# A change to a kernel

A Trainium2 kernel in raw Bass. Each change is traced through the code before it is run; then its result is given, and at the end why.

## The inputs

From the reference program:

~~~python
D_MODEL = 1024
BATCH = 1
SEQ = 256
DEPTH = 2
DEC_BATCH = 8
DEC_SEQ = 1
PAST_LEN = 2048
PAGE_SIZE = 128
N_MIX = 4
N_HEADS = 4
HEAD_DIM = 64
MIX_WIDTH = N_HEADS * HEAD_DIM
RWKV_W_RANK = 64
RWKV_A_RANK = 64
RWKV_G_RANK = 128
RWKV_COLS = 3 * MIX_WIDTH + RWKV_W_RANK + RWKV_A_RANK + RWKV_G_RANK
HGRN_COLS = 4 * MIX_WIDTH
RET_COLS = 4 * MIX_WIDTH
MLSTM_QK = 2 * MIX_WIDTH
MLSTM_COLS = 4 * MIX_WIDTH + 2 * N_HEADS
GATE_COLS = N_MIX * D_MODEL
IN_COLS = RWKV_COLS + HGRN_COLS + RET_COLS + MLSTM_COLS + GATE_COLS
MLSTM_CONV = 4
CHUNK = 64
RET_THETA = 10000.0
PEER_HEADS = 8
PEER_N_KEYS = 128
PEER_N_EXPERTS = PEER_N_KEYS * PEER_N_KEYS
PEER_TOPK = 16
PEER_QDIM = 128
PEER_QHALF = PEER_QDIM // 2
PEER_BLOCK = 256
NORM_EPS = 1e-6
RWKV_GN_EPS = 64e-5
HEAD_NORM_EPS = 1e-5
MASK_NEG = -1e30
LB_FLOOR = 1e-30
kernel_name = 'hybrid_rwkv7_hgrn2_retnet_mlstm_peer_step'
~~~

The reference program's inputs, by name, type and shape:

~~~text
x_prompt: float32 [1, 256, 1024]
x_sample: float32 [8, 1, 1024]
state_rwkv_shift: float32 [2, 8, 1024]
state_rwkv_S: float32 [2, 8, 4, 64, 64]
state_hgrn_S: float32 [2, 8, 4, 64, 64]
state_ret_S: float32 [2, 8, 4, 64, 64]
state_mlstm_conv: float32 [2, 8, 3, 512]
state_mlstm_C: float32 [2, 8, 4, 64, 64]
state_mlstm_n: float32 [2, 8, 4, 64]
state_mlstm_m: float32 [2, 8, 4]
ln1_g: float32 [2, 1024]
w_in: float32 [2, 1024, 8200]
rwkv_mu: float32 [2, 1024]
rwkv_w0: float32 [2, 256]
rwkv_w_up: float32 [2, 64, 256]
rwkv_a0: float32 [2, 256]
rwkv_a_up: float32 [2, 64, 256]
rwkv_g_up: float32 [2, 128, 256]
rwkv_k_k: float32 [2, 256]
rwkv_k_a: float32 [2, 256]
rwkv_r_k: float32 [2, 256]
rwkv_ln_g: float32 [2, 256]
rwkv_ln_b: float32 [2, 256]
hgrn_lb_logits: float32 [2, 256]
hgrn_norm_g: float32 [2, 256]
mlstm_conv_w: float32 [2, 4, 512]
mlstm_conv_b: float32 [2, 512]
mlstm_ig_b: float32 [2, 4]
mlstm_fg_b: float32 [2, 4]
mlstm_norm_g: float32 [2, 256]
w_branch: float32 [2, 4, 256, 1024]
w_out: float32 [2, 1024, 1024]
ln2_g: float32 [2, 1024]
peer_w_q: float32 [2, 1024, 1024]
peer_keys: float32 [2, 8, 2, 128, 64]
peer_u: float32 [2, 16384, 1024]
peer_v: float32 [2, 16384, 1024]
lnf_g: float32 [1024]
~~~

## The kernel

This version passes the check below. Parts that the changes do not touch are left out, as marked.

~~~python
from contextlib import ExitStack
import numpy as np
import concourse.bass as bass
from concourse import mybir
F32 = mybir.dt.float32
U32 = mybir.dt.uint32
ALU = mybir.AluOpType
ACT = mybir.ActivationFunctionType
AX_X = mybir.AxisListType.X
P = 128
D = 1024
KT = D // P
SEQ = 256
NS = 8
N = SEQ + NS
L = 2
H = 4
HD = 64
PR = H // 2
TT = SEQ // P
CH = 64
NCH = SEQ // CH
EXPERTS = 128 * 128
PH = 8
TOPK = 16
# ... lines 26 to 29 left out
N_BLOCKS = N_IN + 4 + 4 + 4
SUB = 16
NSUB = SEQ // SUB
SLOT = 8
# ... lines 34 to 42 stand in the diff
GROUPS = PH // GH
PER_GROUP = GH * TOPK // SLOT
ROUTED, ROUTED_SAMPLES = ((1, 2, 4, 5), (6, 7, 8, 9)), 3
ATT = SEQ + P
# ... lines 47 to 49 left out
HG, RW, RT, ML = 0, 8, 16, 24
# ... lines 51 to 57 left out
NVEC = 18
NGLA = 12
def constants():
    p = np.arange(P)
    head = p // HD
    t = {}
    t["ident"] = np.eye(P)
# ... lines 65 to 79 stand in the diff
    rel = [np.arange(SEQ)[None] - s, np.arange(P, SEQ)[None] - (s + P)]
    t["decay"] = np.concatenate([np.where(r >= 0, np.exp(lg[h] * np.maximum(r, 0)), 0.0) for h in range(H) for r in rel], 1)
    t["decay_end"] = np.stack([np.exp(lg[h] * (SEQ - 1 - (p + P * st))) for st in range(TT) for h in range(H)], 1)
    t["decay_chan"] = np.stack([np.exp(lg[2 * pr + head]) for pr in range(PR)], 1)
# ... lines 84 to 88 left out
    rot = np.zeros((P, P))
    for q in range(P):
        if q % HD < half:
            rot[q + half, q] = -1.0
        else:
            rot[q - half, q] = 1.0
    t["rot"] = rot
    t["channel"] = (p[:, None] % HD == np.arange(HD)[None]).astype(float)
# ... lines 97 to 103 stand in the diff
    t["samples"] = ((h_of[:, None] == np.repeat(np.arange(H), NS)[None]) & (b_of[:, None] == np.tile(np.arange(NS), H)[None]))
    t["group"] = (p[:, None] // 16 == np.arange(NS)[None]).astype(float)
    sel = np.zeros((P, H, P))
# ... lines 107 to 110 left out
    for pr in range(PR):
# ... lines 112 to 116 left out
    at, n = {}, 0
    for k, v in t.items():
        at[k] = (n, v.shape[1])
        n += v.shape[1]
    return np.concatenate([np.asarray(v, np.float32) for v in t.values()], 1).astype(np.float32), at, n
_, CONST_AT, NCONST = constants()
ARENA = 22352
def build(nc, A, O):
    with ExitStack() as ctx:
        def sb(name, shape, dt=F32):
            return ctx.enter_context(nc.sbuf_tensor(name, shape, dt))
# ... lines 128 to 134 left out
        const = sb("const", [P, NCONST])
# ... lines 136 to 143 left out
        st_n = sb("st_n", [P, 16])
        st_shift = sb("st_shift", [P, 8, NS])
        st_conv = sb("st_conv", [P, 4, NS, 3])
        m_old = sb("m_old", [4, NS])
        xn = sb("xn", [P, KT, N])
        ring = sb("ring", [P, 5, BLOCK])
# ... lines 150 to 156 stand in the diff
        small = sb("small", [P, 32])
        arena = sb("arena", [P, ARENA])
        ps = ctx.enter_context(nc.psum_tensor("ps", [P, 8, 512], F32))
        def C(name, n=None):
            a, w = CONST_AT[name]
            return const[:, a:a + (n or w)]
# ... lines 163 to 165 left out
        def carve(*shape, at=None, dt=F32):
            n = int(np.prod(shape))
            if at is None:
                at = top[0]
                top[0] += n
            assert at + n <= ARENA, (at, n)
            v = arena[:, at:at + n]
            if dt != F32:
                v = v.bitcast(dt)
            if len(shape) == 1:
                return v
            names = " ".join(f"d{i}" for i in range(len(shape)))
            return v.rearrange(f"p ({names}) -> p {names}", **{f"d{i}": s for i, s in enumerate(shape)})
        proj = carve(32, N)
        yy = carve(8, N)
# ... lines 181 to 183 left out
        emk = carve(PR, N)
        denk = carve(PR, N)
        sqs = carve(8, N, at=top[0])
# ... lines 187 to 208 stand in the diff
        att = carve(H, ATT)
        ktok = carve(TT, 256)
        sfin = carve(PR, P)
# ... lines 212 to 214 left out
        rows = carve(10, N)
# ... lines 216 to 278 left out
        def row(k):
            return ring[:, k, :] if k < 4 else low_rows[:, k - 4, :]
        for name in (
# ... lines 282 to 288 stand in the diff
                "sp_dfin sp_hfin sp_keys sp_out sp_par sp_rw sp_sr sp_svr sp_svw sp_sw ").split():
            sem(name)
        once = {name: sem(name, False) for name in ("sp_once", "pool_zero", "dve_lb", "act_lb")}
        def S(name):
            return once[name] if name in once else sems[name]
# ... lines 294 to 323 left out
        def bc(ap, k, shape):
            return ap.unsqueeze(k).to_broadcast(shape)
        @block.sync
        def _(e):
            e.dma_start(x[:, :, :], A["x"]).then_inc(S("sp_once"), 16)
            e.dma_start(const[:, :], A["const"]).then_inc(S("sp_once"), 16)
            e.dma_start(glob[:, :], A["glob"]).then_inc(S("sp_once"), 16)
            with e.Fori(0, L) as l:
                def lay(name):
                    return A[name][bass.ds(l, 1)]
                for dst, name in ((par[:, :], "par"), (wa_up[:, :], "wa_up"), (g_up[:, :], "g_up")):
                    e.dma_start(dst, lay(name).rearrange("a p c -> p (a c)")).then_inc(S("sp_par"), 16)
                e.dma_start(w_if[:, :, :].rearrange("p a b -> p (a b)"), lay("w_if").rearrange("a p c -> p (a c)")).then_inc(S("sp_par"), 16)
                for dst, name in ((st[:, :, :, :].rearrange("p a b c -> p (a b c)"), "st"), (st_n[:, :], "st_n"),
                                  (st_shift[:, :, :].rearrange("p a b -> p (a b)"), "st_shift"),
                                  (st_conv[:, :, :, :].rearrange("p a b c -> p (a b c)"), "st_conv"), (m_old[:, :], "m_old")):
                    e.dma_start(dst, lay(name).rearrange("a p c -> p (a c)")).then_inc(S("sp_par"), 16)
                def block_of(j, n):
                    take(e, w_free[j], 1)
                    e.dma_start(ring[:, j, :], A["w"][bass.ds(n, 1)].rearrange("a p c -> p (a c)")).then_inc(w_full[j], 16)
# ... lines 344 to 350 stand in the diff
                e.dma_start(O["scratch"][0:NGLA * NS, :], svt[0:NGLA * NS, :, :].rearrange("p a b -> p (a b)")).then_inc(S("sp_svw"), 16)
                e.dma_start(O["scratch"][NGLA * NS:NVEC * NS, :], svt2[0:(NVEC - NGLA) * NS, :, :].rearrange("p a b -> p (a b)")).then_inc(S("sp_svw"), 16)
                e.wait_ge(S("sp_svw"), 32)
                e.dma_start(gv[:, :, :], O["scratch"].rearrange("(v b) (q k) -> (b q) v k", v=NVEC, k=16)).then_inc(S("sp_svr"), 16)
                for n, v in enumerate((V_V, V_V + 1, V_V + 2, RW_V)):
                    src = O["scratch"][v * NS:(v + 1) * NS, :].rearrange("b (h c) -> (b h) c", c=HD)
                    e.dma_start(gvv[:, n, :], bc(src, 1, [32, 4, HD])).then_inc(S("sp_svr"), 16)
                e.wait_ge(S("dve_shift"), 1)
                e.dma_start(O["shift"][bass.ds(l, 1)].rearrange("a p c -> p (a c)"), out_shift[:, :, :].rearrange("p a b -> p (a b)")).then_inc(S("sp_out"), 16)
# ... lines 360 to 370 left out
                for name, src in (("conv", out_conv[:, :, :, :].rearrange("p a b c -> p (a b c)")), ("m", out_m[:, :]),
                                  ("st", st[:, :, :, :].rearrange("p a b c -> p (a b c)")), ("st_n", st_n[:, :])):
                    e.dma_start(O[name][bass.ds(l, 1)].rearrange("a p c -> p (a c)"), src).then_inc(S("sp_out"), 16)
                e.wait_ge(S("dve_x"), KT)
                e.dma_start(keys[:, :, :].rearrange("p a b -> p (a b)"), lay("keys").rearrange("a p c -> p (a c)")).then_inc(S("sp_keys"), 16)
                e.wait_ge(S("dve_route"), GROUPS - 1)
                e.dma_start(O["scratch_i"][:, :], eidx_s[0:NS * PH, :]).then_inc(S("sp_sw"), 16)
                e.dma_start(O["scratch_g"][:, :], gate_s[0:NS * PH, :]).then_inc(S("sp_sw"), 16)
                e.wait_ge(S("sp_sw"), 32)
                e.dma_start(es, O["scratch_i"].rearrange("r (g j) -> (r g) j", j=8).bitcast(U32)).then_inc(S("sp_sr"), 16)
                e.dma_start(gs, O["scratch_g"].rearrange("r (g j) -> (r g) j", j=8)).then_inc(S("sp_sr"), 16)
                e.wait_ge(S("sp_out"), 5 * 16)
                e.wait_ge(S("sp_rw"), 16)
# ... lines 384 to 395 left out
        def _(e):
            mm = e.matmul
            def bank(b, n=N, lo=0):
                return ps[:, b, lo:lo + n]
# ... lines 400 to 407 left out
            with e.Fori(0, L) as l:
                sum_squares(sqs, 1)
                e.wait_ge(S("dve_xn"), 1)
                def column_tile(t):
# ... lines 412 to 415 left out
                    for kt in range(KT):
                        at = b * D + kt * P
                        m = mm(bank(b), ring[:, j, at:at + P], xn[:, kt, :], start=kt == 0, stop=kt == KT - 1)
                    m.then_inc(bank_full[b], 1)
                nothing = C("zero", P)
# ... lines 421 to 426 left out
                for t in range(32):
# ... lines 428 to 450 left out
                    if t == 25:
                        mm(bank(6, 512), nothing, const[:, 0:512], start=True, stop=False, skip_group_check=True)
                        for c in range(1, NSUB):
                            e.wait_ge(S("dve_hs"), c)
                            for h in range(H):
                                pr, q = divmod(h, 2)
                                ch = slice(HD * q, HD * q + HD)
# ... lines 458 to 462 left out
                def gate_products(n, banks):
                    for g, kt in [next(products) for _ in range(n)]:
                        b, j = banks[g % 2], g // 2 % 4
                        if kt == 0:
                            if g % 2 == 0:
                                take(e, w_full[j], 16)
                            take(e, bank_free[b], 1)
                        at = (g % 2) * D + kt * P
                        m = mm(bank(b), ring[:, j, at:at + P], xn[:, kt, :], start=kt == 0, stop=kt == KT - 1)
                        if kt == KT - 1:
                            m.then_inc(bank_full[b], 1)
                def gate_tiles(n, banks=(2, 3)):
                    gate_products(n * KT, banks)
                def open_banks(*banks):
                    for b in banks:
                        e.sem_inc(bank_free[b], 1)
# ... lines 479 to 501 left out
                e.wait_ge(S("dve_kr"), 1)
                for n, src in enumerate((proj[:, RW + 4:RW + 6, :], al, kb)):
                    for tt in range(TT):
# ... lines 505 to 583 stand in the diff
                    for n, src in enumerate((v_tiles, k_tiles)):
                        for tt in range(TT):
                            for pr in range(PR):
# ... lines 587 to 593 stand in the diff
                        if h >= 2:
                            e.wait_ge(S("dve_att"), 4 * mixer + h - 1)
                        mm(bank(b, SEQ), keyz[:, mixer, q, pr, 0:P], q_[:, pr, 0:SEQ], start=True, stop=True)
# ... lines 597 to 602 stand in the diff
                            pad = HD - HD * q
                            if tt:
                                m = mm(late, values(tt, h, pad), att[:, h, SEQ:ATT], start=False, stop=False, skip_group_check=True)
# ... lines 606 to 615 left out
                    e.wait_ge(S("dve_kw"), mixer + 1)
# ... lines 617 to 619 left out
                                   start=tt == 0, stop=tt == TT - 1)
                    if mixer:
                        for pr in range(PR):
# ... lines 623 to 632 stand in the diff
                causal(0, qr, kq, proj[:, RT + 4:RT + 6, :])
                for g in range(2):
                    for kt in range(KT):
# ... lines 636 to 665 left out
                mm(bank(7, HD), C("quads"), sa, start=True, stop=True).then_inc(S("pe_step"), 1)
# ... lines 667 to 687 left out
                for o in range(KT):
# ... lines 689 to 691 left out
                    for m_, b in enumerate(BRANCH_BANKS):
                        take(e, bank_free[b], 1)
                        for k in range(2):
                            at = (o % 2) * D + (2 * m_ + k) * P
# ... lines 696 to 698 left out
                def project(src, tag, done):
                    for o in range(KT):
# ... lines 701 to 705 left out
                        for kt in range(KT):
                            at = (o % 2) * D + kt * P
# ... lines 708 to 713 left out
                for o in range(KT + 1):
                    if o < KT:
# ... lines 716 to 719 left out
                        for kt in range(KT):
                            at = (o % 2) * D + kt * P
# ... lines 722 to 785 left out
        def _(e):
            own = Own(e, "act_own")
            act = e.activation
            def bank(b, n=N, lo=0, p0=0, p1=P):
                return ps[p0:p1, b, lo:lo + n]
# ... lines 791 to 800 left out
            with e.Fori(0, L) as l:
# ... lines 802 to 816 left out
                for t in range(8, 32):
# ... lines 818 to 828 left out
                    if t == 20:
                        e.wait_ge(S("pe_step"), step("pe_vt"))
                        e.wait_ge(S("pool_hy"), SUB - 1)
                        for tt in range(TT):
                            src = bank(7, 256, 256 * tt).rearrange("p (h v) -> p h v", v=HD)
# ... lines 834 to 846 left out
                def gate_tiles(n, banks=(2, 3)):
                    for g in [next(gate) for _ in range(n)]:
                        b = banks[g % 2]
                        take(e, bank_full[b], 1)
                        act(gates[g], bank(b), ACT.Sigmoid if g >= EARLY_GATES else ACT.Copy).then_inc(bank_free[b], 1)
                        if g % 2:
                            e.sem_inc(w_free[g // 2 % 4], 1)
                e.wait_ge(S("dve_xs"), 1)
                act(proj[0:HD, RW + 6, :], proj[0:HD, RW + 6, :], ACT.Tanh)
                act(proj[:, RW + 7, :], proj[:, RW + 7, :], ACT.Sigmoid).then_inc(S("act_step"), 1)
# ... lines 857 to 860 left out
                for pr in range(PR):
                    act(gg[:, pr, :], bank(6 + pr), ACT.Copy).then_inc(S("act_wag"), 1)
# ... lines 863 to 871 left out
                act(e_b[:, :, :], al[:, :, :], ACT.Exp)
                act(e_n[:, :, :], al[:, :, :], ACT.Exp, scale=-1.0)
                act(e_p[:, :, :], kb[:, :, :], ACT.Exp).then_inc(S("act_step"), 1)
# ... lines 875 to 899 stand in the diff
                    e.wait_ge(S("pe_co"), mixer + 1)
                    for pr in range(PR):
                        act(yy[:, 4 + 2 * mixer + pr, 0:SEQ], bank(pr, SEQ), ACT.Copy)
                        if mixer:
                            act(denk[:, pr, 0:SEQ], bank(2 + pr, SEQ), ACT.Abs)
                    e.wait_ge(S("pe_cf"), mixer + 1)
# ... lines 906 to 908 left out
                    act(sfin[:, :, :].rearrange("p a b -> p (a b)"), bank(6, 256), ACT.Copy).then_inc(S("act_co"), 1)
                    e.wait_ge(S("act_co"), mixer + 1)
                    e.dma_start(O["p_ret" if not mixer else "p_ml"][bass.ds(l, 1)].rearrange("a p c -> p (a c)"), sfin[:, :, :].rearrange("p a b -> p (a b)")).then_inc(S("sp_dfin"), 16)
                    if mixer:
                        e.dma_start(O["p_n"][bass.ds(l, 1)].rearrange("a p c -> p (a c)"), nfin).then_inc(S("sp_dfin"), 16)
# ... lines 914 to 917 left out
                act(rows[0:4, 1, :], ps[0:4, 3, 0:N], ACT.Identity, bias=V("fg_b")[0:4, :]).then_inc(S("act_step"), 1)
                e.wait_ge(S("dve_r1"), 1)
                own(act(rows[0:4, 3, :], rows[0:4, 2, :], ACT.Exp, scale=-1.0))
                act(rows[0:4, 3, :], rows[0:4, 3, :], ACT.Ln, bias=const[0:4, CONST_AT["eps"][0] + 3:CONST_AT["eps"][0] + 4]).then_inc(S("act_step"), 1)
# ... lines 922 to 925 left out
                for t in range(4):
                    dst, src = (qr, kq)[t // 2][:, t % 2, :], cv[:, t, :]
                    act(dst[:, 0:SEQ], src[:, 0:SEQ], ACT.Silu, bias=V("cb", t))
                    act(dst[:, SEQ:N], src[:, SEQ:288].rearrange("p (b j) -> p b j", j=4)[:, :, 3], ACT.Silu, bias=V("cb", t)).then_inc(S("act_silu"), 1)
# ... lines 930 to 1001 left out
                def gelu(k, n):
# ... lines 1003 to 1005 left out
                    act(dg[:, k, :], gd[:, k, :], ACT.Copy, scale=hge[:, k:k + 1]).then_inc(S("act_dg"), 1)
# ... lines 1007 to 1031 left out
                sums_out(2)
                layer_end(e, "act")
            root(1, rstd)
        @block.gpsimd
# ... lines 1036 to 1048 stand in the diff
                own.clear()
                def by_head(n, src):
                    for q in range(2):
                        h = slice(HD * q, HD * q + HD)
                        i = e.tensor_copy(keyz[h, n, q, :, :], src[h, :, :])
                    return i
# ... lines 1055 to 1060 left out
                    tt_(pairs[j], before[:, :, :, 1:], sub(HG + 2)[:, :, :, 1:SUB + 1 - j], ALU.mult).then_inc(S("pool_hg"), 1)
                y_sub = yy[:, 2:4, 0:SEQ].rearrange("p a (c w) -> p a c w", w=SUB)
                for j in range(1, SUB):
                    e.wait_ge(S("dve_ht"), j + 1)
# ... lines 1065 to 1076 stand in the diff
                own.clear()
                def indices(par, src):
                    own(e.tensor_copy(ix[:, par, :], src))
                def fetch(par, first=False):
                    for k in range(SLOT):
# ... lines 1082 to 1086 left out
                        e.indirect_dma_start(out=row(k), out_offset=None, in_=A["uv"],
                                             in_offset=bass.IndirectOffsetOnAxis(ap=ix[:, par, k:k + 1], axis=0)).then_inc(row_full[k], 16)
# ... lines 1089 to 1102 left out
        def _(e):
            own = Own(e, "dve_own")
            tt_, ts, stt = e.tensor_tensor, e.tensor_scalar, e.scalar_tensor_tensor
            def bank(b, n=N, lo=0, p0=0, p1=P):
                return ps[p0:p1, b, lo:lo + n]
# ... lines 1108 to 1129 left out
            with e.Fori(0, L) as l:
# ... lines 1131 to 1216 left out
                tt_(kb, al, loga[:, :, 0:SEQ], ALU.subtract).then_inc(S("dve_cum"), 1)
# ... lines 1218 to 1226 left out
                tt_(kb, kn[:, :, 0:SEQ], e_n, ALU.mult).then_inc(S("dve_kr"), 1)
                e.wait_ge(S("pe_step"), step("pe_rk"))
                for pr in range(PR):
# ... lines 1230 to 1281 stand in the diff
                    e.tensor_copy(sv[:, :, n, :], src[:, :, SEQ:N])
                own(e.tensor_copy(sv[:, :, V_F + 1, :], bc(C("decay_chan"), 2, [P, PR, NS])))
                e.sem_inc(S("dve_qk"), 1)
                def causal(mixer, last):
                    for h in range(H):
                        e.wait_ge(S("pe_sc"), 4 * mixer + h + 1)
# ... lines 1288 to 1290 left out
                    e.wait_ge(S("act_cv"), mixer + 1)
# ... lines 1292 to 1309 left out
                for j in range(4):
                    for t in range(4):
                        w = V("cw", 4 * t + j)
                        src = cpad[:, t, j:j + 288]
# ... lines 1314 to 1337 left out
                for h in range(H):
                    src = bank(h // 2, SEQ, SEQ * (h % 2))
# ... lines 1340 to 1392 left out
                e.sem_inc(S("dve_yy"), 1)
# ... lines 1394 to 1397 left out
                e.sem_inc(S("dve_yc"), 1)
# ... lines 1399 to 1409 left out
                e.sem_inc(S("dve_yn"), 1)
# ... lines 1411 to 1470 left out
                        e.sem_inc(S("dve_top"), 1)
# ... lines 1472 to 1499 left out
                def group_routing(tt, g):
                    at = slice(g * GH * TOPK, (g + 1) * GH * TOPK)
# ... lines 1502 to 1509 left out
                for tt in range(TT):
# ... lines 1511 to 1513 left out
                    now = {}
# ... lines 1515 to 1540 left out
            squares(sqs)
            norm(1, lambda kt: glob[:, kt:kt + 1])
INS = dict(x=[P, KT * N], const=[P, NCONST], glob=[P, NGLOB], par=[L, P, NPAR], wa_up=[L, P, 256], g_up=[L, P, 256],
# ... lines 1544 to 1550 stand in the diff
    a = {k: np.asarray(v) for k, v in inputs.items()}
    def chan(z):
        z = np.moveaxis(z, -1, 0)
        return np.moveaxis(z.reshape((z.shape[0] // P, P) + z.shape[1:]), 1, 0)
    def per_layer(f):
        return np.stack([f(l) for l in range(L)])
# ... lines 1557 to 1595 left out
    feed = dict(
# ... lines 1597 to 1601 left out
        st_n=a["state_mlstm_n"].reshape(L, P, 16),
# ... lines 1603 to 1609 left out
    O = {k: nc.dram_tensor(f"out_{k}", OUTS[k], F32, kind="ExternalOutput").ap() for k in OUTS}
    O["scratch"] = nc.dram_tensor("scratch", [NVEC * NS, 256], F32, kind="Internal").ap()
    O["scratch_i"] = nc.dram_tensor("scratch_i", [NS * PH, TOPK], F32, kind="Internal").ap()
    O["scratch_g"] = nc.dram_tensor("scratch_g", [NS * PH, TOPK], F32, kind="Internal").ap()
# ... lines 1614 to 1621 left out
    conv = o["conv"].reshape(L, P, 4, NS + 1, 3).transpose(0, 3, 4, 2, 1).reshape(L, NS + 1, 3, 512)
    m = o["m"].transpose(0, 2, 1)
    st = o["st"].reshape(L, NS, H, 4, 4, 16, HD).transpose(0, 4, 1, 2, 3, 5, 6).reshape(L, 4, NS, H, HD, HD)
# ... lines 1625 to 1631 stand in the diff
            pair_blocks(o["p_ml"]), p_n, m[:, 0:1],
            shift[:, 1:], st[:, 3].transpose(0, 1, 2, 4, 3), st[:, 0], st[:, 1], conv[:, 1:], st[:, 2],
            o["st_n"].reshape(L, NS, H, HD), m[:, 1:])
~~~

## The check

Each version is built for the chip and then run in the instruction-level simulator with its race detector on. The run must end, and the outputs must be finite and agree with the reference within bounds. A version can fail by a data race, a semaphore race, a deadlock, NaN or inf, wrong values, a read of memory that it has not written, or a refusal by the build. The simulator fills memory that was never written with NaN and refuses most reads of bytes that still belong to an earlier tile.

## Change 1, to the kernel above

~~~diff
--- before.py
+++ after.py
@@ -34,9 +34,10 @@
 PAIRS_AFTER = {9: (0,), 10: (1,), 11: (2,), 12: (3,), 13: (4, 5), 14: (6, 7), 15: (8, 9), 16: (10, 11), 17: (12, 13), 18: (14, 15)}
 EARLY_GATES = 14
 RWKV_GATES = 4
-CHAIN_GATES = 3
+CHAIN_GATES = 2
 GATES_AT = (2, 7, 2, 1)
 VAR_BANKS = (0, 1, 4, 5, 6, 7, 0, 1)
+ROT_BANKS = (3, 4, 5, 0)
 BRANCH_BANKS = (0, 1, 4, 5)
 BRANCH_SLOTS = (0, 1, 2, 3)
 GH = 2
@@ -65,15 +66,14 @@
     t["ones"] = np.ones((P, P))
     t["headsum"] = (head[:, None] == head[None]).astype(np.float64)
     t["headmean"] = t["headsum"] / HD
-    s, c = p[:, None], p[None]
-    same = (s // CH) == (c // CH)
-    strict, incl = same & (s < c), same & (s <= c)
-    t["chunkmask"] = np.concatenate([strict, incl, strict, incl], 1)
+    s, c = p[:, None] % CH, np.arange(CH)[None]
+    t["chunkmask"] = np.concatenate([s < c, s <= c, s < c, s <= c], 1).astype(float)
     levels = []
     for k in range(6):
         b = 1 << k
         levels.append(-((s // (2 * b) == c // (2 * b)) & (s % (2 * b) >= b) & (c % (2 * b) < b)).astype(float))
     t["levels"] = np.concatenate(levels, 1)
+    s, c = p[:, None], p[None]
     tri = (s <= c).astype(float)
     t["causal"] = np.concatenate([tri, np.ones((P, P)), tri], 1)
     lg = np.log(1.0 - 2.0 ** (-5.0 - np.arange(H)))
@@ -97,7 +97,6 @@
     t["onespad"] = np.tile(np.repeat([0.0, 1.0, 0.0], HD), (P, 1))
     t["chunkstart"] = np.tile((np.arange(SEQ) % CH != 0).astype(float), (P, 1))
     t["substart"] = np.tile((np.arange(SEQ) % SUB != 0).astype(float), (P, 1))
-    t["rows"] = np.stack([head == 0, head == 1, -1.0 * (head == 0), -1.0 * (head == 1)], 1)
     t["iota16"] = np.tile(np.arange(16.0), (P, 1))
     t["quads"] = (p[:, None] // 4 == p[None] // 4).astype(float)
     b_of, h_of = p // 16, (p // 4) % 4
@@ -150,7 +149,6 @@
         layer_off = sb("layer_off", [P, 1])
         keyz = sb("keyz", [P, 2, 2, PR, SEQ])
         vpad = sb("vpad", [P, 2, H, 3 * HD])
-        upad = sb("upad", [P, H, 3 * HD])
         out_shift = sb("sb_shift", [P, 8, NS + 1])
         out_conv = sb("sb_conv", [P, 4, NS + 1, 3])
         out_m = sb("sb_m", [4, NS + 1])
@@ -187,22 +185,21 @@
         mix = top[0]
         diff = carve(8, N)
         loga, aa, kk, kn, kka, t1 = [carve(PR, N) for _ in range(6)]
-        chunk_m = carve(8, 512, at=mix)
+        chunk_m = carve(8, 4 * CH, at=mix + 8 * N)
         al, kb = carve(PR, SEQ, at=mix), carve(PR, SEQ, at=mix + 512)
         e_p = carve(PR, SEQ, at=mix + 1024)
         e_n = carve(PR, SEQ, at=mix + 1536)
-        rr = carve(TT, H, P, at=mix + 8 * N + 4 * PR * N)
+        rr = carve(TT, H, CH, at=mix + 8 * N + 4 * PR * N)
         e_b = carve(PR, SEQ)
         kr = carve(PR, TT, 256)
-        xm = carve(8, P, at=RW * N)
-        xt = carve(8, P, at=RW * N + 8 * P)
+        xx = carve(TT, 2, H, CH, at=RW * N)
         alt, kbt = carve(TT, 256), carve(TT, 256)
-        vc = carve(NCH, 256)
+        vtok = carve(TT, 256)
+        uu = carve(256)
         bv = carve(TT, 256, at=mix - 2 * PR * N)
         pm = carve(256, at=mix - 2 * PR * N + 512)
-        sb1 = carve(PR, P, at=mix - 2 * PR * N + 768)
-        sbd2 = carve(2, PR, P)
-        sbd = sbd2[:, NCH % 2, :, :]
+        state2 = carve(2, PR, HD)
+        scaled = carve(PR, HD)
         top[0] = mix
         qr, kq, u1, u2 = [carve(PR, N) for _ in range(4)]
         carve(112)
@@ -282,7 +279,7 @@
                 "act_co act_cv act_ps act_q act_rt act_silu act_step act_top act_var act_wa act_wag act_y "
                 "dve_att dve_cm dve_cum dve_cv dve_dt dve_hg dve_inv dve_kk2 dve_kr dve_kw dve_mg dve_pm "
                 "dve_hb dve_hk dve_hp dve_ht dve_hs dve_hy dve_po dve_qk dve_qz dve_r dve_r1 dve_rk dve_route dve_rows dve_sa dve_sbd dve_shift dve_sq dve_st dve_sv "
-                "dve_top dve_u dve_x dve_xn dve_xs dve_yc dve_yn dve_yy "
+                "dve_top dve_u dve_x dve_xn dve_xs dve_y dve_yc dve_yn dve_yy "
                 "pe_cf pe_cm pe_co pe_ctr pe_hh pe_ks pe_p pe_ps pe_s pe_sc pe_ss pe_y pe_step pe_t pe_u pe_var pe_wo "
                 "pe_wq dve_hid act_dg pe_acc pe_xa act_acc "
                 "pool_hg pool_hy pool_kz "
@@ -344,7 +341,7 @@
                 for n in range(20):
                     block_of(n % 4, l * N_BLOCKS + n)
                 e.wait_ge(S("dve_sbd"), NCH + 1)
-                e.dma_start(O["p_rw"][bass.ds(l, 1)].rearrange("a p c -> p (a c)"), sbd[:, :, :].rearrange("p a b -> p (a b)")).then_inc(S("sp_rw"), 16)
+                e.dma_start(O["p_rw"][bass.ds(l, 1)].rearrange("a p c -> p (a c)"), state2[:, NCH % 2, :, :].rearrange("p a b -> p (a b)")).then_inc(S("sp_rw"), 16)
                 for j in range(4):
                     block_of(j, l * N_BLOCKS + N_MIXED + 4 + j)
                 e.wait_ge(S("act_step"), step("act_svt"))
@@ -505,79 +502,86 @@
                         for pr in range(PR):
                             m = e.transpose(ps[:, 4 + n, tt * 256 + pr * P:tt * 256 + pr * P + P], src[:, pr, tt * P:tt * P + P], C("ident"))
                 m.then_inc(S("pe_step"), 1)
-                e.wait_ge(S("pool_kz"), 1)
-                for n in range(TT * H):
-                    tt, h = divmod(n, H)
-                    pr, q = divmod(h, 2)
-                    b = (7, 0, 1)[n % 3]
-                    if n >= 3:
-                        e.wait_ge(S("dve_cm"), n - 2)
-                    mm(bank(b, 256), keyz[:, 0, q, pr, tt * P:tt * P + P], kr[:, pr, tt, :], start=True, stop=True)
-                    mm(bank(b, 256, 256), keyz[:, 1, q, pr, tt * P:tt * P + P], kr[:, pr, tt, :], start=True, stop=True)\
-                        .then_inc(S("pe_cm"), 1)
+                def chunk(u):
+                    return slice(CH * u, CH * u + CH)
+                for k in range(TT * 2):
+                    tt, q = divmod(k, 2)
+                    b = (7, 0, 1)[k % 3]
+                    if k >= 3:
+                        e.wait_ge(S("dve_cm"), k - 2)
+                    for pr in range(PR):
+                        pair_ = kr[chunk(q), pr, tt, :].rearrange("p (a b) -> p a b", b=P)
+                        for n, src in enumerate((al, kb)):
+                            for u in range(2):
+                                m = mm(ps[chunk(u), b, pr * 256 + n * P:pr * 256 + n * P + P], src[chunk(q), pr, tt * P + u * CH:tt * P + u * CH + CH],
+                                       pair_[:, :, chunk(u)], start=True, stop=True)
+                    m.then_inc(S("pe_cm"), 1)
+                def heads_of(tt):
+                    for h in range(H):
+                        for u in range(2):
+                            yield h, u, chunk(u), tt * H + h
                 e.wait_ge(S("act_step"), step("act_vpad"))
-                e.wait_ge(S("dve_cm"), 8)
-                for n in range(TT * H):
-                    tt, h = divmod(n, H)
-                    m = mm(bank(2, HD, tt * 256 + h * HD), chunk_m[:, n, 256:384], vpad[:, tt, h, HD:2 * HD], start=True, stop=True)
+                e.wait_ge(S("dve_cm"), 4)
+                for tt in range(TT):
+                    for h, u, on, n in heads_of(tt):
+                        m = mm(ps[on, 2, tt * 256 + h * HD:tt * 256 + h * HD + HD], chunk_m[on, n, 2 * CH:3 * CH], vtok[on, tt, h * HD:h * HD + HD], start=True, stop=True)
                 m.then_inc(S("pe_step"), 1)
-                def open_y(tt):
-                    mm(bank(1 + tt, 256), nothing, const[:, 0:256], start=True, stop=False)
-                    for pr in range(PR):
-                        for q in range(2):
-                            mm(bank(1 + tt, P, pr * P), vpad[:, tt, 2 * pr + q, HD - HD * q:3 * HD - HD * q], chunk_m[:, tt * H + 2 * pr + q, 384:512],
+                def open_y(u):
+                    mm(bank(1 + u, 512), nothing, const[:, 0:512], start=True, stop=False, skip_group_check=True)
+                    for tt in range(TT):
+                        for h in range(H):
+                            pr, q = divmod(h, 2)
+                            at = pr * SEQ + (2 * tt + u) * CH
+                            mm(ps[chunk(q), 1 + u, at:at + CH], vtok[chunk(u), tt, h * HD:h * HD + HD], chunk_m[chunk(u), tt * H + h, 3 * CH:4 * CH],
                                start=False, stop=False, skip_group_check=True)
                 open_y(0)
                 for k in range(6):
                     for tt in range(TT):
                         e.wait_ge(S("dve_inv"), max(2 * k + tt, 1))
-                        for h in range(H):
-                            n = tt * H + h
-                            m = mm(bank(3 + tt, P, h * P), chunk_m[:, n, 0:P], xm[:, n, :], start=True, stop=True)
+                        for h, u, on, n in heads_of(tt):
+                            m = mm(ps[on, 3 + tt, h * CH:h * CH + CH], chunk_m[on, n, 0:CH], xx[on, tt, 0, h, :], start=True, stop=True)
                         m.then_inc(S("pe_t"), 1)
                     for tt in range(TT):
                         e.wait_ge(S("dve_r"), 2 * k + tt + 1)
-                        for h in range(H):
-                            n = tt * H + h
-                            mm(bank(5 + tt, P, h * P), xt[:, n, :], rr[:, tt, h, :], start=True, stop=True)
-                        for h in range(H):
-                            n = tt * H + h
-                            m = mm(bank((7, 0)[tt], P, h * P), rr[:, tt, h, :], xt[:, n, :], start=True, stop=True)
+                        if k < 5:
+                            for h, u, on, n in heads_of(tt):
+                                mm(ps[on, 5 + tt, h * CH:h * CH + CH], xx[on, tt, 1, h, :], rr[on, tt, h, :], start=True, stop=True)
+                        for h, u, on, n in heads_of(tt):
+                            m = mm(ps[on, 5 + tt, 256 + h * CH:256 + h * CH + CH], rr[on, tt, h, :], xx[on, tt, 1, h, :], start=True, stop=True)
                         m.then_inc(S("pe_p"), 1)
                 e.wait_ge(S("act_step"), step("act_bv"))
                 open_y(1)
+                e.wait_ge(S("dve_inv"), 13)
+                mm(bank(6, 512), nothing, const[:, 0:512], start=True, stop=False, skip_group_check=True)
+                open_banks(7, 0)
                 for c in range(NCH):
-                    tt, cp = c // 2, HD * (c % 2)
+                    tt, u = divmod(c, 2)
+                    on = chunk(u)
+                    heads = [(h, h // 2, chunk(h % 2), tt * H + h, slice(h * HD, h * HD + HD)) for h in range(H)]
                     e.wait_ge(S("dve_sbd"), c + 1)
-                    if c == 0:
-                        e.wait_ge(S("dve_inv"), 13)
-                        open_banks(7, 0)
-                    now = sbd2[:, c % 2, :, :]
-                    for pr in range(PR):
-                        m = mm(bank(3, P, pr * P), kr[:, pr, tt, 0:P], now[:, pr, :], start=True, stop=True)
+                    now = state2[:, c % 2, :, :]
+                    for h, pr, ch, n, v in heads:
+                        m = mm(ps[on, 3 + 2 * (h % 2), pr * HD:pr * HD + HD], kr[ch, pr, tt, chunk(u)], now[ch, pr, :], start=True, stop=True)
                     m.then_inc(S("pe_ks"), 1)
-                    gate_products(4, (7, 0))
+                    for h, pr, ch, n, v in heads:
+                        mm(ps[ch, 6, (c * PR + pr) * HD:(c * PR + pr) * HD + HD], kbt[on, tt, v], vtok[on, tt, v], start=False, stop=False, skip_group_check=True)
+                    gate_products(2, (7, 0))
                     e.wait_ge(S("dve_pm"), c + 1)
-                    for h in range(H):
-                        m = mm(bank(4, HD, h * HD), xt[:, tt * H + h, :], pm[:, h * HD:h * HD + HD], start=True, stop=True)
+                    for h, pr, ch, n, v in heads:
+                        m = mm(ps[on, 4, v], xx[on, tt, 1, h, :], pm[on, v], start=True, stop=True)
                     m.then_inc(S("pe_u"), 1)
-                    gate_products(CHAIN_GATES * KT // NCH - 4, (7, 0))
+                    gate_products(CHAIN_GATES * KT // NCH - 2, (7, 0))
                     e.wait_ge(S("dve_u"), c + 1)
-                    for pr in range(PR):
-                        out = bank(6, P, pr * P)
-                        mm(out, alt[:, tt, pr * P:pr * P + P], upad[:, 2 * pr:2 * pr + 2, HD:2 * HD], start=True, stop=False)
-                        m = mm(out, kbt[:, tt, pr * P:pr * P + P], vc[:, c, pr * P:pr * P + P], start=False, stop=True)
+                    for h, pr, ch, n, v in heads:
+                        m = mm(ps[ch, 6, (c * PR + pr) * HD:(c * PR + pr) * HD + HD], alt[on, tt, v], uu[on, v], start=False, stop=False, skip_group_check=True)
                     m.then_inc(S("pe_s"), 1)
-                    for pr in range(PR):
-                        out = bank(1 + tt, CH, pr * P + cp)
-                        mm(out, now[:, pr, :], kr[:, pr, tt, P + cp:P + cp + CH], start=False, stop=False, skip_group_check=True)
-                        for q in range(2):
-                            n = tt * H + 2 * pr + q
-                            m = mm(out, upad[:, 2 * pr + q, HD - HD * q:3 * HD - HD * q], chunk_m[:, n, P + cp:P + cp + CH],
-                                   start=False, stop=False, skip_group_check=True)
-                    if c % 2:
-                        m = mm(bank(1 + tt, 256), nothing, const[:, 0:256], start=False, stop=True)
-                    m.then_inc(S("pe_y"), 1)
+                    for h, pr, ch, n, v in heads:
+                        at = slice(pr * SEQ + c * CH, pr * SEQ + c * CH + CH)
+                        mm(ps[ch, 1 + h % 2, at], now[ch, pr, :], kr[ch, pr, tt, P + u * CH:P + u * CH + CH], start=False, stop=False, skip_group_check=True)
+                        mm(ps[ch, 1 + u, at], uu[on, v], chunk_m[on, n, CH:2 * CH], start=False, stop=False, skip_group_check=True)
+                for b in (6, 1, 2):
+                    m = mm(bank(b, 512), nothing, const[:, 0:512], start=False, stop=True, skip_group_check=True)
+                m.then_inc(S("pe_y"), 1)
                 close_banks(7, 0)
                 def causal(mixer, q_, k_tiles, v_tiles):
                     e.wait_ge(S("dve_qk"), mixer + 1)
@@ -587,7 +591,7 @@
                                 m = e.transpose(ps[:, 4 + n, tt * 256 + pr * P:tt * 256 + pr * P + P], src[:, pr, tt * P:tt * P + P], C("ident"))
                     m.then_inc(S("pe_ctr"), 1)
                     close_banks(6, 7)
-                    e.wait_ge(S("pool_kz"), mixer + 2)
+                    e.wait_ge(S("pool_kz"), mixer + 1)
                     for h in range(H):
                         pr, q = divmod(h, 2)
                         b = 6 + h % 2
@@ -597,6 +601,7 @@
                         mm(bank(b, P, SEQ), keyz[:, mixer, q, pr, P:SEQ], q_[:, pr, P:SEQ], start=True, stop=True).then_inc(S("pe_sc"), 1)
                     e.wait_ge(S("act_cv"), mixer + 1)
                     e.wait_ge(S("dve_att"), 4 * mixer + 4)
+                    e.wait_ge(S("dve_y"), 1)
                     def over_keys(out, late, values):
                         for q, tt in ((0, 0), (0, 1), (1, 1), (1, 0)):
                             h = 2 * pr + q
@@ -623,10 +628,9 @@
                             for tt in range(TT):
                                 m = mm(bank(6, 1, 256 + pr), ktok[:, tt, pr * P:pr * P + P], C("ones", 1), start=tt == 0, stop=tt == TT - 1)
                     m.then_inc(S("pe_cf"), 1)
-                e.wait_ge(S("act_y"), TT)
                 e.wait_ge(S("dve_sbd"), NCH + 1)
                 for t in range(4):
-                    m = mm(bank(t), C("rot"), proj[:, RT + t, :], start=True, stop=True)
+                    m = mm(bank(ROT_BANKS[t]), C("rot"), proj[:, RT + t, :], start=True, stop=True)
                 m.then_inc(S("pe_step"), 1)
                 open_banks(6, 7)
                 gate_tiles(1, (6, 7))
@@ -875,25 +879,17 @@
                 act(sv[:, :, RW_W, :], loga[:, :, SEQ:N], ACT.Exp).then_inc(S("act_step"), 1)
                 gate_tiles(RWKV_GATES // 2, (6, 7))
                 e.wait_ge(S("pe_step"), step("pe_tr"))
-                e.wait_ge(S("pool_kz"), 1)
-                for tt in range(TT):
-                    src = bank(4, 256, 256 * tt)
-                    act(vpad[:, tt, :, HD:2 * HD], src.rearrange("p (h c) -> p h c", c=HD), ACT.Copy)
-                    for q in range(2):
-                        act(vc[:, 2 * tt + q, :], src, ACT.Copy, scale=C("rows")[:, q:q + 1])
-                    act(alt[:, tt, :], bank(5, 256, 256 * tt), ACT.Copy)
-                    i = act(kbt[:, tt, :], bank(6, 256, 256 * tt), ACT.Copy)
+                for dst, b in ((vtok, 4), (alt, 5), (kbt, 6)):
+                    i = act(dst[:, :, :].rearrange("p a b -> p (a b)"), bank(b, 512), ACT.Copy)
                 i.then_inc(S("act_step"), 1)
                 e.wait_ge(S("pe_step"), step("pe_bv"))
                 act(bv[:, :, :].rearrange("p a b -> p (a b)"), bank(2, 512), ACT.Copy).then_inc(S("act_step"), 1)
-                for c in range(NCH):
-                    if c:
-                        gate_tiles(1, (7, 0))
-                    if c % 2:
-                        e.wait_ge(S("pe_y"), c + 1)
-                        act(yy[:, 0:2, c // 2 * P:c // 2 * P + P], bank(1 + c // 2, 2 * P).rearrange("p (a b) -> p a b", b=P), ACT.Copy).then_inc(S("act_y"), 1)
+                gate_tiles(CHAIN_GATES, (7, 0))
+                e.wait_ge(S("pe_y"), 1)
+                act(yy[:, 0:2, 0:SEQ], bank(1, 512).rearrange("p (a b) -> p a b", b=SEQ), ACT.Copy).then_inc(S("act_y"), 1)
                 def causal(mixer):
                     e.wait_ge(S("pe_ctr"), mixer + 1)
+                    e.wait_ge(S("pool_kz"), mixer + 1)
                     for tt in range(TT):
                         act(vpad[:, tt, :, HD:2 * HD], bank(4, 256, 256 * tt).rearrange("p (h c) -> p h c", c=HD), ACT.Copy)
                     act(ktok[:, :, :].rearrange("p a b -> p (a b)"), bank(5, 512), ACT.Copy).then_inc(S("act_cv"), 1)
@@ -1036,13 +1032,13 @@
         def _(e):
             own = Own(e, "pool_own")
             tt_ = e.tensor_tensor
-            for t in (keyz, vpad, upad):
+            for t in (keyz, vpad):
                 n = len(t.shape) - 1
                 names = " ".join(f"d{i}" for i in range(n))
                 idx = tuple(slice(None) for _ in t.shape)
                 i = e.memset(t[idx].rearrange(f"p {names} -> p ({names})"), 0.0)
                 i.then_inc(S("pool_zero"), 1)
-            e.wait_ge(S("pool_zero"), 3)
+            e.wait_ge(S("pool_zero"), 2)
             for k in range(SLOT):
                 e.sem_inc(row_free[k], 1)
             with e.Fori(0, L) as l:
@@ -1065,12 +1061,8 @@
                     if j > 1:
                         e.wait_ge(S("pool_hy"), j - 1)
                     tt_(y_sub[:, :, :, j:], y_sub[:, :, :, j:], pairs[j], ALU.add).then_inc(S("pool_hy"), 1)
-                e.wait_ge(S("dve_kr"), 1)
-                e.wait_ge(S("pool_zero"), 3)
-                by_head(0, al)
-                by_head(1, kb).then_inc(S("pool_kz"), 1)
+                e.wait_ge(S("pool_zero"), 2)
                 e.wait_ge(S("dve_qk"), 1)
-                e.wait_ge(S("pe_cm"), 8)
                 by_head(0, kq[:, :, 0:SEQ]).then_inc(S("pool_kz"), 1)
                 e.wait_ge(S("dve_qk"), 2)
                 by_head(1, kq[:, :, 0:SEQ]).then_inc(S("pool_kz"), 1)
@@ -1230,52 +1222,56 @@
                     i = tt_(vb[:, pr, :], bank(2 + pr), v[:, pr, :], ALU.mult)
                 own(i)
                 e.wait_ge(S("act_step"), step("act_vpad"))
-                e.wait_ge(S("pool_kz"), 1)
-                for n in range(TT * H):
-                    e.wait_ge(S("pe_cm"), n + 1)
-                    tt_(chunk_m[:, n, :], bank((7, 0, 1)[n % 3], 512), C("chunkmask"), ALU.mult).then_inc(S("dve_cm"), 1)
-                e.wait_ge(S("dve_cm"), 8)
+                for k in range(TT * 2):
+                    e.wait_ge(S("pe_cm"), k + 1)
+                    tt_(chunk_m[:, H * (k // 2) + k % 2:H * (k // 2) + H:2, :], bank((7, 0, 1)[k % 3], 512).rearrange("p (a b) -> p a b", b=4 * CH), bc(C("chunkmask"), 1, [P, 2, 4 * CH]), ALU.mult)\
+                        .then_inc(S("dve_cm"), 1)
                 e.wait_ge(S("act_step"), step("act_sv0"))
-                ident8 = bc(C("ident"), 1, [P, 8, P])
-                e.tensor_copy(xm, ident8)
-                e.tensor_copy(xt, ident8).then_inc(S("dve_inv"), 1)
+                e.tensor_copy(xx.rearrange("p a b c d -> p (a b c) d"), bc(C("channel"), 1, [P, TT * 2 * H, CH])).then_inc(S("dve_inv"), 1)
                 for k_ in range(6):
-                    lev = CONST_AT["levels"][0] + k_ * P
+                    lev = CONST_AT["levels"][0] + k_ * CH
                     for tt in range(TT):
                         e.wait_ge(S("pe_t"), 2 * k_ + tt + 1)
-                        tt_(rr[:, tt, :, :], bank(3 + tt, 512).rearrange("p (a b) -> p a b", b=P), bc(const[:, lev:lev + P], 1, [P, H, P]), ALU.mult)\
+                        tt_(rr[:, tt, :, :], bank(3 + tt, 256).rearrange("p (a b) -> p a b", b=CH), bc(const[:, lev:lev + CH], 1, [P, H, CH]), ALU.mult)\
                             .then_inc(S("dve_r"), 1)
                     for tt in range(TT):
                         e.wait_ge(S("pe_p"), 2 * k_ + tt + 1)
-                        for b, m_ in ((5 + tt, xm), ((7, 0)[tt], xt)):
-                            d = m_[:, tt * H:tt * H + H, :].rearrange("p a b -> p (a b)")
-                            i = tt_(d, d, bank(b, 512), ALU.add)
-                        i.then_inc(S("dve_inv"), 1)
-                e.wait_ge(S("dve_inv"), 13)
-                own(e.memset(sbd, 0.0))
+                        d = xx[:, tt, k_ // 5:2, :, :].rearrange("p a b c -> p (a b c)")
+                        tt_(d, d, bank(5 + tt, 512 - 256 * (k_ // 5), 256 * (k_ // 5)), ALU.add).then_inc(S("dve_inv"), 1)
+                e.memset(scaled, 0.0)
+                own(e.memset(state2[:, 0, :, :], 0.0))
                 e.sem_inc(S("dve_sbd"), 1)
                 e.wait_ge(S("act_step"), step("act_bv"))
                 for c in range(NCH):
                     tt, q = divmod(c, 2)
+                    on = slice(CH * q, CH * q + CH)
                     e.wait_ge(S("pe_ks"), c + 1)
-                    tt_(pm, bank(3, 256), bv[:, tt, :], ALU.add).then_inc(S("dve_pm"), 1)
+                    odd = lambda t, j: t.rearrange("p (a b c) -> p a b c", b=2, c=HD)[:, :, j, :]
+                    for j in range(2):
+                        i = tt_(odd(pm[on, :], j), bank(3 + 2 * j, 2 * HD, 0, CH * q, CH * q + CH).rearrange("p (a c) -> p a c", c=HD), odd(bv[on, tt, :], j), ALU.add)
+                    i.then_inc(S("dve_pm"), 1)
                     e.wait_ge(S("pe_u"), c + 1)
-                    ts(upad[:, :, HD:2 * HD], bank(4, 256).rearrange("p (h c) -> p h c", c=HD), C("rows")[:, 2 + q:3 + q], None, ALU.mult)\
-                        .then_inc(S("dve_u"), 1)
+                    ts(uu[on, :], bank(4, 256, 0, CH * q, CH * q + CH), -1.0, None, ALU.mult).then_inc(S("dve_u"), 1)
                     e.wait_ge(S("pe_s"), c + 1)
-                    own(tt_(sb1, sbd2[:, c % 2, :, :], bank(6, 256).rearrange("p (a b) -> p a b", b=P), ALU.add))
+                    new = state2[:, (c + 1) % 2, :, :]
+                    end = lambda pr, c_: e_b[:, pr, c_ * CH + CH - 1:c_ * CH + CH]
                     for pr in range(PR):
-                        at = c * CH + CH - 1
-                        i = stt(sbd2[:, (c + 1) % 2, pr, :], sb1[:, pr, :], e_b[:, pr, at:at + 1], C("headsum"), ALU.mult, ALU.mult)
+                        i = stt(new[:, pr, :], bank(6, HD, (c * PR + pr) * HD), end(pr, c), scaled[:, pr, :], ALU.mult, ALU.add)
                     i.then_inc(S("dve_sbd"), 1)
+                    if c < NCH - 1:
+                        e.wait_ge(S("dve_sbd"), c + 2)
+                        for pr in range(PR):
+                            i = ts(scaled[:, pr, :], new[:, pr, :], end(pr, c + 1), None, ALU.mult)
+                        own(i)
                 e.wait_ge(S("dve_sbd"), NCH + 1)
-                e.wait_ge(S("act_y"), TT)
+                e.wait_ge(S("act_y"), 1)
+                tt_(yy[:, 0:2, 0:SEQ], yy[:, 0:2, 0:SEQ], bank(2, 512).rearrange("p (a b) -> p a b", b=SEQ), ALU.add).then_inc(S("dve_y"), 1)
                 e.wait_ge(S("pe_step"), step("pe_rot"))
                 for t in range(4):
                     sc_ = 1.0 if t < 2 else HD ** -0.5
                     dst = (qr, kq)[t // 2][:, t % 2, :]
                     stt(u1[:, 0, :], proj[:, RT + t, :], sc_, C("cos"), ALU.mult, ALU.mult)
-                    own(stt(u2[:, 0, :], bank(t), sc_, C("sin"), ALU.mult, ALU.mult))
+                    own(stt(u2[:, 0, :], bank(ROT_BANKS[t]), sc_, C("sin"), ALU.mult, ALU.mult))
                     i = tt_(dst, u1[:, 0, :], u2[:, 0, :], ALU.add)
                     own(i)
                 for n, src in ((V_K + 1, kq), (V_Q + 1, qr)):
@@ -1544,7 +1540,7 @@
            w_if=[L, P, KT * 8], st=[L, P, 4 * 16 * HD], st_n=[L, P, 16], st_shift=[L, P, 8 * NS], st_conv=[L, P, 4 * NS * 3],
            m_old=[L, 4, NS], keys=[L, P, PH * 256], w=[L * N_BLOCKS, P, BLOCK], uv=[L * EXPERTS, 2 * D])
 OUTS = dict(y=[P, KT * N], shift=[L, P, 8 * (NS + 1)], conv=[L, P, 4 * (NS + 1) * 3], m=[L, 4, NS + 1], st=[L, P, 4 * 16 * HD],
-            st_n=[L, P, 16], p_rw=[L, P, 2 * P], p_ret=[L, P, 2 * P], p_ml=[L, P, 2 * P], p_n=[L, P, PR], p_hg=[L, P, PR * HD])
+            st_n=[L, P, 16], p_rw=[L, P, PR * HD], p_ret=[L, P, 2 * P], p_ml=[L, P, 2 * P], p_n=[L, P, PR], p_hg=[L, P, PR * HD])
 def kernel(**inputs):
     import concourse.bacc as bacc
     from concourse.bass_utils import run_bass_kernel_spmd
@@ -1625,7 +1621,7 @@
     def pair_blocks(z):
         z = z.reshape(L, 2, HD, PR, 2, HD)
         return np.stack([z[:, h % 2, :, h // 2, h % 2, :] for h in range(H)], 1)[:, None]
-    p_rw = pair_blocks(o["p_rw"]).transpose(0, 1, 2, 4, 3)
+    p_rw = o["p_rw"].reshape(L, 2, HD, PR, HD).transpose(0, 3, 1, 4, 2).reshape(L, 1, H, HD, HD)
     p_hg = o["p_hg"].reshape(L, 2, HD, PR, HD).transpose(0, 3, 1, 2, 4).reshape(L, 1, H, HD, HD)
     p_n = o["p_n"].reshape(L, 2, HD, PR).transpose(0, 3, 1, 2).reshape(L, 1, H, HD)
     return (y[:SEQ][None], y[SEQ:, None], shift[:, 0:1], p_rw, p_hg, pair_blocks(o["p_ret"]), conv[:, 0:1],
~~~

### Trace

1. Hunks in diff order.
- Constants: `CHAIN_GATES` 3 to 2, new `ROT_BANKS = (3, 4, 5, 0)`; `chunkmask` and `levels` shrink to 64-wide blocks, `rows` goes.
- Buffers: `upad` goes; `chunk_m`, `rr`, `xx`, `vtok`, `uu`, `state2`, `scaled` are carved anew.
- `dve_y` is declared; the `p_rw` DMA reads `state2`.
- PE: half-array products for masks, bv, inverse and chunk chain; banks 0 to 7; `pe_y` increments once.
- PE causal: `pool_kz` drops to `mixer + 1`; a `dve_y` wait is added; rotation uses the new banks, its `act_y` wait removed.
- ACT: three plain evacuations, one `yy` copy. Pool: two memsets, the first `by_head` pair removed.
- DVE: matching evacuations, a new state update, and the addition of bank 2 to `yy`.
- `p_rw` output is `PR * HD` wide and is unpacked differently.

2. Mask shapes and counts. `pair_[:, :, chunk(u)]` is 2 by 64, so each matmul fills 128 columns. Columns `pr*256 + n*128` are 0, 128, 256, 384: one 512-word bank. k=0 is tt 0, q 0, bank 7; k=3 is tt 1, q 1, bank 7 again, after `dve_cm` >= 1. DVE writes `chunk_m` indices `H*(k//2)+k%2` by 2: 0,2; 1,3; 4,6; 5,7. Eight heads are covered, and `dve_cm` ends at 4, which PE awaits. The counts agree.

3. Could two row tiles write one bank and quadrant together? The Trainium skill's PSUM page says this raises a collision. In the mask step q fixes both row tile and bank. In `open_y(u)`, rows are `chunk(u)` and the bank is `1 + u`. In the chain, `now[ch]` goes to bank `1 + h % 2` and `uu[on]` to bank `1 + u`, so each bank again has one row tile. State products use banks 3 and 5 by head parity. The bv and inverse products map rows 0-63 to output partitions 0-63 and 64-127 to 64-127, which are different quadrants. Bank 6 takes row tile u of chunk c; the next chunk changes u only after `dve_sbd` >= c+2. The suspicion closes.

4. Overlays. `al` and `kb` occupy mix..mix+1024. `chunk_m` starts at mix+2112 and holds 2048 words, ending at 4160; `rr` runs 4224 to 4736. `xx` takes 2*2*4*64 = 1024 words from `RW*N`, while the v tiles start 4*264 = 1056 words in. PE can read `al` and `kb` during mask writes without overlap. `chunk_m` covers `loga`, whose ACT read precedes the `act_vpad` increment that DVE awaits. These ranges are clean. Whether later carvings touch `state2` before the `p_rw` DMA ends rests on lines left out.

5. Inverse. For k=5 only columns 256..511 are written and `d` starts at part 1: `512 - 256 = 256` words at offset 256. `dve_inv` is 1 + 12 = 13. PE waits for 13 before restarting bank 6, so the last DVE read of 6 has finished. The increment counts for `pe_t`, `pe_p` and `dve_r` are 12 each, consistent.

6. Chain, c=0. `dve_sbd` is 1 after the memsets. PE writes banks 3 and 5, then kbt products at bank 6 columns 0..127. DVE makes the half of `pm`; PE forms bank 4; DVE makes `uu[on]`; PE adds alt products and increments `pe_s` to 1. DVE reads bank 6 columns 0..127 and raises `dve_sbd` to 2. Meanwhile PE writes only banks 1 and 2 for y, and gate products use 7 and 0. At c=1 PE waits `dve_sbd` >= 2 before its bank 6 write. The read is ordered before that write.

7. Gates: 2*8/4 = 4 products a chunk, split 2 and 2; ACT takes 2 tiles. PE and ACT agree. `state2` buffers alternate: DVE overwrites buffer (c+1)%2 after `pe_s` >= c+1, and the y reads of c-1 precede that in PE's in-order matmuls. `scaled` is zero for c=0, right for a zero initial state.

8. Chain, last trip c=3. Question: does the bank 6 protection of step 6 also hold at the end? After `pe_s` reaches 4, DVE runs
`stt(new[:, pr, :], bank(6, HD, (c * PR + pr) * HD), ...)` for columns 384..511, then raises `dve_sbd` to 5. PE goes on with eight pairs of y matmuls, whose inputs are already waited for, and then reaches
`for b in (6, 1, 2): m = mm(bank(b, 512), nothing, const[:, 0:512], start=False, stop=True, ...)`.
The first trip writes all 512 columns of bank 6 over all 128 partitions. Between the `pe_s` increment and this matmul there is no wait. PE's wait `dve_sbd` >= `NCH + 1` stands after `close_banks`, before the rotation, thus after the write. `close_banks(7, 0)` also follows, and concerns gate banks.

9. Does anything indirect order them? The DVE read waits for `pe_s` 4, which precedes the closing matmul; it does not wait for `pe_y`. PE's last DVE wait is `dve_u` >= 4, before DVE's bank 6 read. Gate waits were consumed before `dve_u` and involve ACT only. Thus neither direction is ordered. Adding zero leaves the numbers unchanged but is still a PSUM write. The Trainium skill's PSUM page says TensorE writing while VectorE reads the same bank and quadrant is a collision. This pair is open on every pass through the layer loop.

10. Remaining places. `pe_y` = 1 lets ACT read bank 1; `act_y` = 1 then lets DVE read bank 2 and add to `yy`. Rotation banks 3, 4, 5, 0 differ from both, so the removed `act_y` wait closes. Causal later waits `act_cv` and `dve_y` before reusing banks 1 and 2. `pool_kz` now has two increments, matching `mixer + 1`; ACT's wait on it implies the `vpad` memsets. The `p_rw` reshape follows (channel, pr, value) and transposes to value by key.

11. Weighing. Shapes and counts hold in the printed lines, and no circular wait appears. The closing zero matmul on bank 6 against DVE's final state read has no edge in either direction and does not depend on an unseen line. The forecast is a race on PSUM bank 6, reported at the last chunk of the first layer.

Verdict before the run: it fails with a data race (chance of passing: 6 in 100).

### Result

The version failed with a data race.

~~~text
PsumBankConflict: PSUM bank conflict (core 0): DVE READ(ps) and the earlier PE WRITE(ps) both use PSUM bank 6, partitions 0-31, and nothing orders them: the earlier instruction is PE instruction #864 and engine DVE is only synchronized with PE instructions through #855.
Prior Instruction I-1705 :  PE Matmult out=[dt.float32@ps_set+3072:[[4096, 128], [1, 512]]] in=[dt.float32@const_set:[[5718, 128], [1, 512]], dt.float32@const_set+5458:[[5718, 128], [1, 128]]] start_tensor_calc=False stop_tensor_calc=True tile_size=(128, 128) tile_position=(0, 0) 
Current Instruction I-5939 : DVE TensorScalarPtr wait:S[pe_s]>=4 out=[dt.float32@arena_set+21568:[[22352, 128], [1, 64]]] in=[dt.float32@ps_set+3456:[[4096, 128], [1, 64]], dt.float32@arena_set+18495:[[22352, 128], [1, 1]], dt.float32@arena_set+21824:[[22352, 128], [1, 64]]] op0=AluOpType.mult reverse0=False op1=AluOpType.add reverse1=False apply_transpose=False is_tensor_scalar_addr=False is_scalar_tensor_tensor=True is_tensor_tensor_scan=False negate_second_output=False 
~~~

## Trying a fix

Steps 8 and 9 found it: PE #864 is the closing zero matmul on bank 6, and DVE I-5939, waiting only for `pe_s` >= 4, reads column 384 there. The write needs `dve_sbd` >= `NCH + 1`; closing banks 1 and 2 first keeps `pe_y` free of that wait.

~~~diff
--- before.py
+++ after.py
@@ -580,7 +580,9 @@
                         mm(ps[ch, 1 + h % 2, at], now[ch, pr, :], kr[ch, pr, tt, P + u * CH:P + u * CH + CH], start=False, stop=False, skip_group_check=True)
                         mm(ps[ch, 1 + u, at], uu[on, v], chunk_m[on, n, CH:2 * CH], start=False, stop=False, skip_group_check=True)
-                for b in (6, 1, 2):
+                for b in (1, 2):
                     m = mm(bank(b, 512), nothing, const[:, 0:512], start=False, stop=True, skip_group_check=True)
                 m.then_inc(S("pe_y"), 1)
+                e.wait_ge(S("dve_sbd"), NCH + 1)
+                mm(bank(6, 512), nothing, const[:, 0:512], start=False, stop=True, skip_group_check=True)
                 close_banks(7, 0)
                 def causal(mixer, q_, k_tiles, v_tiles):
~~~

The fifth `dve_sbd` increment follows both final state reads, so the closing write is ordered after them. DVE reaches it from `pe_s` 4, already issued, so no circular wait arises; `pe_y` still counts one and covers banks 1 and 2. Later users of bank 6 follow on PE. What remains is a fault the race hid, likeliest in carved ranges such as `state2` against later buffers, or in gate counts on left-out lines. Chance of passing: 85 in 100.

The patched version failed with a data race.

~~~text
RaceCondition: Single-core race (core 0)
WRITE(arena) without proper synchronization with prior op READ(arena) that updates sp_rw to 16, but this WRITE only waited on sp_rw >= 0. The prior op is SDMA packets on HWDGE queue of SP (qSPDynamicHW) engines 0,1,2,3,4,5,6,7,8,9,10,11,12,13,14,15 (#32 on engine 0).
Prior Instruction I-278 :  SP DMACopy out=[dt.float32@out_p_rw_set:R[SP_tmp_276][[128, 128], [1, 128]], R64[SP_bcreg1_lo:SP_bcreg1_hi]] in=[dt.float32@arena_set+21568:[[22352, 128], [1, 128]], R64[SP_bcreg1_lo:SP_bcreg1_hi]] queue=qSPDynamicHW mode=Copy oob_is_err=True cce_op=AluOpType.bypass single_packet=False ant_dge_precooked=True  update:S[sp_rw]+=16
Current Instruction I-6031 : DVE TensorTensor out=[dt.float32@arena_set+21566:[[22352, 4], [1, 8]]] in=[dt.float32@arena_set+18910:[[22352, 4], [1, 8]], dt.float32@arena_set+21550:[[22352, 4], [1, 8]]] op=AluOpType.subtract 
~~~

### A second try, on top of the first

The run shows the bank 6 fault gone and a hidden one behind it. The `p_rw` DMA I-278 reads `state2[:, 0]` at arena 21568..21695. DVE's I-6031 writes 21566..21573 and has not waited for `sp_rw` 16. The change set this off: `sbd2` followed `alt`, `kbt` (1024 words) and `vc` (1024), so buffer 0 was 21824..22079; `vtok` (512) and `uu` (256) put `state2` 256 words lower, beneath a later buffer, likely one carved on a left-out line after `top[0] = mix`. The DMA source must lie off that buffer. Carving `scaled` first and 128 spare words next returns `state2` to 21824, inside the range from which the passing version sent `p_rw`. A DVE wait for `sp_rw` would order DVE directly, and other engines only through DVE's later increments.

~~~diff
--- before.py
+++ after.py
@@ -199,6 +199,7 @@
         bv = carve(TT, 256, at=mix - 2 * PR * N)
         pm = carve(256, at=mix - 2 * PR * N + 512)
+        scaled = carve(PR, HD)
+        carve(PR * HD)
         state2 = carve(2, PR, HD)
-        scaled = carve(PR, HD)
         top[0] = mix
         qr, kq, u1, u2 = [carve(PR, N) for _ in range(4)]
~~~

`scaled` now takes 21568..21695 and `state2` 21824..22079, under the limit of 22352. Buffer 0, which the DMA reads, lies wholly in the old `sbd` range, and later carvings are unchanged, so any write there is ordered as in the passing version. `scaled` is read by DVE only, before later buffers are due. The remaining risk is another fault further on, in the new gate order, the `p_rw` unpacking or a count on left-out lines. Chance of passing: 84 in 100.

The patched version passed the check.

The second run confirms both repairs in the simulator; the patched version was not run on a chip. The patch cures both faults and keeps the half-array products. The new wait repeats the one that stood before the rotation, with only the closing matmul on bank 6 and `close_banks(7, 0)` between. It gives up 128 arena words as padding. That the overlapping buffer is carved after `top[0] = mix` was a guess at left-out lines. That no unordered write reaches the new place of `state2` rests on the run, because not all the later buffers and their writes are printed. DVE waiting for `sp_rw` 16 is another place to mend the reported pair.

## Why change 1 failed

The deciding rule for the first fault is bank-wide: two engines may not use one bank and quadrant at once unless something orders them. It comes from the message and the PSUM page of the Trainium skill, and adding zero does not exempt the write. In this chain the kernel before the change had a closing zero matmul only on `bank(1 + tt, 256)`, never on bank 6, and each chunk's bank 6 state products all preceded its `pe_s` increment.

The second fault has its own rule: bytes that a DMA reads may be overwritten only by a write that is ordered after that read, as by a wait for the DMA's full completion increment. The DMA's wait for `dve_sbd` orders the state writes before its read, not the read before later writes. Before the change the source's place in the arena gave no such unordered write in the check.

The PSUM page says colliding readers mostly get wrong data and the run ends with status 1004, so on a chip the state read could return wrong data whenever the two accesses overlap (not run).

The trace in hindsight. Step 8 decided the first fault, and step 9 found no indirect order.

Step 8 is false in "eight pairs of y matmuls": `heads` has H = 4 entries, so there are four pairs, eight matmuls. Step 9 is false in "involve ACT only": `gate_products` also has `take(e, w_full[j], 16)`, which a DMA from sync raises. Step 3 is false in "q fixes both row tile and bank": the bank is `(7, 0, 1)[k % 3]`, so bank 7 takes q = 0 at k = 0 and q = 1 at k = 3. What keeps those two apart is the wait for `dve_cm` >= 1 before k = 3, which follows DVE's read of the k = 0 products. None of the three touches the finding.

Step 4 left open whether a later carving touches `state2` before the `p_rw` DMA ends. The first try's run answered it: one does, unordered. The patched version, with `state2` moved, passed.

To carry over. When a change adds a matmul to a PSUM bank, one that only adds zero included, check that something orders it with every other engine's reads and writes of any column of that bank in the quadrants it writes. An access released by a semaphore that PE incremented before the new matmul is not ordered with it by that semaphore. When a change shifts a buffer in a shared arena, check also that later writes to its new bytes are ordered after the full completion of any DMA that reads it.
